# A change to a kernel

A Trainium2 kernel in raw Bass for eight cores. Each change is traced through the code before it is run; then its result is given, and at the end why.

## The inputs

From the reference program:

~~~python
D_MODEL = 1024
BATCH = 1
SEQ = 1024
DEPTH = 1
CHUNK = 64
D_MIX = D_MODEL
HG_WIDTH = D_MIX // 2
DA_WIDTH = D_MIX - HG_WIDTH
HG_HEADS = 4
HG_DK = HG_WIDTH // HG_HEADS
HG_DV = HG_DK
DA_HEADS = 4
DA_DV = DA_WIDTH // DA_HEADS
DA_DH = DA_DV // 2
Q_BLOCK = 128
HG_Q_COLS = HG_HEADS * HG_DK
HG_F_COLS = HG_HEADS * HG_DK
HG_I_COLS = HG_HEADS * HG_DV
HG_G_COLS = HG_HEADS * HG_DV
DA_Q_COLS = DA_HEADS * 2 * DA_DH
DA_K_COLS = DA_HEADS * 2 * DA_DH
DA_V_COLS = DA_HEADS * DA_DV
D_IN = HG_Q_COLS + HG_F_COLS + HG_I_COLS + HG_G_COLS + DA_Q_COLS + DA_K_COLS + DA_V_COLS
D_CAT = HG_HEADS * HG_DV + DA_HEADS * DA_DV
PEER_HEADS = 8
PEER_N_KEYS = 128
PEER_N_EXPERTS = PEER_N_KEYS * PEER_N_KEYS
PEER_D_KEY = 256
PEER_HALF = PEER_D_KEY // 2
PEER_TOPK = 16
TOKEN_BLOCK = 128
RMS_EPS = 1e-6
kernel_name = "hymba_hgrn2_diffattn_peer_block"
_drawn_inputs = setup_inputs
def setup_inputs(seed: int = 0) -> dict:
    key = jax.random.key(seed)
    ks = jax.random.split(key, 16)
    f32 = jnp.float32
    nrm = lambda k, shape, s: jax.random.normal(k, shape, f32) * s
    gain = lambda k, shape: 1.0 + 0.02 * jax.random.normal(k, shape, f32)
    return {
        "x": nrm(ks[0], (BATCH, SEQ, D_MODEL), 1.0),
        "norm_mix_w": gain(ks[1], (DEPTH, D_MODEL)),
        "w_in": nrm(ks[2], (DEPTH, D_MODEL, D_IN), D_MODEL ** -0.5),
        "hgrn_lb_param": nrm(ks[3], (DEPTH + 1, HG_HEADS * HG_DK), 0.5),
        "hgrn_norm_w": gain(ks[4], (DEPTH, HG_DV)),
        "diff_lambda": nrm(ks[5], (DEPTH, 4, DA_DH), 0.1),
        "diff_norm_w": gain(ks[6], (DEPTH, DA_DV)),
        "w_out": nrm(ks[7], (DEPTH, D_CAT, D_MODEL), D_CAT ** -0.5),
        "norm_ffn_w": gain(ks[8], (DEPTH, D_MODEL)),
        "peer_w_query": nrm(ks[9], (DEPTH, D_MODEL, PEER_HEADS * PEER_D_KEY), D_MODEL ** -0.5),
        "peer_sub_keys": nrm(ks[10], (DEPTH, PEER_HEADS, 2, PEER_N_KEYS, PEER_HALF), PEER_HALF ** -0.5),
        "peer_u": nrm(ks[11], (DEPTH, PEER_N_EXPERTS, D_MODEL), D_MODEL ** -0.5),
        "peer_v": nrm(ks[12], (DEPTH, PEER_N_EXPERTS, D_MODEL), 0.5),
        "norm_final_w": gain(ks[13], (D_MODEL,)),
    }
def setup_inputs(seed=0):
    import zlib
    import numpy as np
    out = dict(_drawn_inputs(seed))
    spreads = {}
    factors = {}
    for name, (base, spread) in spreads.items():
        noise = np.random.default_rng([zlib.crc32(name.encode()), seed]).standard_normal(out[name].shape)
        drawn = base * np.exp(spread * noise) if base else spread * noise
        out[name] = __import__('jax').numpy.asarray(drawn.astype(out[name].dtype))
    for name, factor in factors.items():
        out[name] = (out[name] * factor).astype(out[name].dtype)
    return out
~~~

## The kernel

This version passes the check below. Parts that the changes do not touch are left out, as marked.

~~~python
from contextlib import ExitStack
import concourse.bass as bass
import numpy as np
from concourse import mybir
F32 = mybir.dt.float32
F32R = mybir.dt.float32r
U32 = mybir.dt.uint32
ALU = mybir.AluOpType
ACT = mybir.ActivationFunctionType
AX_X = mybir.AxisListType.X
CORES = 8
P = 128
T = 1024
D = 1024
KD = D // P
TT = T // P
HEADS = 4
# ... lines 18 to 21 left out
KEYS = 128
# ... lines 23 to 26 left out
RING = 8
# ... lines 28 to 30 left out
Q_, F_, I_, G_, DQ_, DK_, DV_ = range(7)
ORDER = (F_, Q_, I_, DQ_, DK_, G_, DV_)
GROUPS = [(s, g) for s in ORDER for g in (range(8) if s in (F_, I_, DK_, DV_) else range(1))]
GROUP = {sg: n for n, sg in enumerate(GROUPS)}
# ... lines 35 to 37 left out
def feature_tile(s, g):
    return (g % HEADS, g // HEADS) if s == F_ else (g // 2, g % 2)
def half(i):
    return slice(512 * i, 512 * (i + 1))
def group_bank(n):
    return F_BANKS[n] if n < 8 else (n - 6) % 3
def evacuator(n):
    return "dve" if GROUPS[n][0] in (F_, DK_) else "act"
def evacuated(n):
    return evacuator(n), sum(evacuator(m) == evacuator(n) for m in range(n + 1))
def spread(ap, axis, n):
    ap = ap.unsqueeze(axis)
    shape = list(ap.shape)
    shape[axis] = n
    return ap.broadcast_to(shape)
class Links:
    def __init__(self, eng, sem):
        self.eng, self.sem, self.n = eng, sem, 0
    def __call__(self, ins):
        self.n += 1
        ins.then_inc(self.sem, 1)
        self.eng.wait_ge(self.sem, self.n)
def build(nc, x_t, x_n, w_in, w_out, w_q, sub_t, uv, norm_mix, norm_ffn, norm_ffn_t, norm_fin, lb, hg_norm, da_norm, lam, cst,
          level_masks, key_mask, out):
    with ExitStack() as ctx:
        base = (nc.sbuf_base + 127) // 128 * 128
        def at(name, kb, shape, dt=F32):
            return nc.alloc_sbuf_tensor_at(name, shape, dt, offset=base + int(kb * 1024))
        def sem(name):
            return ctx.enter_context(nc.semaphore(name))
        PS = ctx.enter_context(nc.psum_tensor("PS", [P, 8, 512], F32))
        def bank(b):
            return PS[:, b, :]
        def flat(b, n=2):
            return PS[:, b:b + n, :].rearrange("p a b -> p (a b)")
        def tiles(b, n=1):
            return PS[:, b:b + n, :].rearrange("p a (b c) -> p (a b) c", c=P)
# ... lines 75 to 78 left out
        mix_w = at("mix_w", 3.25, [P, KD])
        lb_in = at("lb_in", 3.3125, [P, 2, HEADS])
# ... lines 81 to 88 left out
        h_ss, h_r, y_bias, y_r = (small[:, 56 + i:57 + i] for i in range(4))
        y_ss = small[:, 60:62]
        l_sum, l_rec, mx, nmx = (small[:, 64 + 8 * i:72 + 8 * i].rearrange("p (h c) -> p h c", c=2) for i in range(4))
        g_nmax, g_sum, g_rec = (small[:, 96 + 8 * i:104 + 8 * i] for i in range(3))
# ... lines 93 to 99 stand in the diff
        SQ = at("SQ", 172, [P, KD, T])
        SSQ = at("SSQ", 164, [P, T])
        F, DK = at("F", 128, [P, HEADS, T]), at("DK", 128, [P, HEADS, T])
        INP, DV = at("INP", 144, [P, TT, 512]), at("DV", 144, [P, TT, 512])
        QRAW = at("QRAW", 204.5, [P, 512])
        Q, DQ, GATE = (at(n, 160 + 2 * i, [P, HEADS, P]) for i, n in enumerate(("Q", "DQ", "GATE")))
        LOGF, KOWN, STATE = (at(n, 166 + 2 * i, [P, HEADS, P]) for i, n in enumerate(("LOGF", "KOWN", "STATE")))
# ... lines 107 to 109 left out
        M = [at(f"M{i}", 199 + 4 * i, [P, 8, P]) for i in range(2)]
        PROD = [at(f"PROD{i}", 181 + 4 * i, [P, T - P]) for i in range(2)]
        KT = at("KT", 190, [P, TT - 1, 512])
        HGJ = at("HGJ", 172, [P, 512])
# ... lines 114 to 133 stand in the diff
        GEXP = at("GEXP", 164.5, [P, SLOTS])
        SU = [at(f"SU{i}", 188 + i, [P, 2, KEYS]) for i in range(2)]
        SU2 = at("SU2", 190, [P, 2, KEYS])
        CAND, CAND2 = at("CAND", 191, [P, TOPK * TOPK]), at("CAND2", 192, [P, TOPK * TOPK])
        EQ, EQ2 = at("EQ", 193, [P, 2, TOPK, TOPK]), at("EQ2", 195, [P, 2, TOPK, TOPK])
        TOPV, TOPI = at("TOPV", 197, [P, 2, TOPK]), at("TOPI", 197.25, [P, 2, TOPK], U32)
        TOPC, TOPP = at("TOPC", 197.5, [P, SLOTS]), at("TOPP", 198, [P, TOPK], U32)
# ... lines 141 to 154 stand in the diff
            sem(n) for n in ("xh", "xl", "sq_done", "ssq_done", "w_hi", "w_used"))
        w_lo = {"pool": sem("w_lo_pool"), "dve": sem("w_lo_dve")}
        rstd_out, q_raw, q_tr, q_own = (sem(n) for n in ("rstd_out", "q_raw", "q_tr", "q_own"))
        set_up, sum_done, root_done, rstd_ready, proj_done = (
            sem(n) for n in ("set_up", "sum_done", "root_done", "rstd_ready", "proj_done"))
        out_of = {"act": sem("evac_act"), "dve": sem("evac_dve")}
        lb_shift, lb_exp = sem("lb_shift"), sem("lb_exp")
        f_sig, f_ready, log_done, kt_ready, kt_tr, kt_out, state_done, state_out = (
            sem(n) for n in ("f_sig", "f_ready", "log_done", "kt_ready", "kt_tr", "kt_out", "state_done", "state_out"))
        hg_diff, hg_exp, hg_q, hg_k, hg_scores, hg_mask, hg_o, hg_root, hg_ready, gate_ready = (
            sem("hg_" + n) for n in ("diff", "exp", "q", "k", "scores", "mask", "o", "root", "ready", "gate"))
        at_s, at_max, at_exp, at_comb, at_tr, at_t, at_o, da_root, da_ready = (
            sem(n) for n in ("at_s", "at_max", "at_exp", "at_comb", "at_tr", "at_t", "at_o", "da_root", "da_ready"))
        wo_hi, wo_lo = sem("wo_hi"), [sem(f"wo_lo{part}") for part in range(2)]
        mt_tr, mt_hi, mt_lo, wo_done, h_ready, h_root, h_tr, hw_out, h_norm = (
            sem(n) for n in ("mt_tr", "mt_hi", "mt_lo", "wo_done", "h_ready", "h_root", "h_tr", "hw_out", "h_norm"))
        q_done, q_out, sc_done, sc_out, su_used, idx_ready, top_ready, g_exp, g_ready = (
            sem(n) for n in ("q_done", "q_out", "sc_done", "sc_out", "su_used", "idx_ready", "top_ready", "g_exp", "g_ready"))
        dot, diag, fma, y_half, y_sq, y_bias_ready, y_root, y_norm = (
            sem(n) for n in ("dot", "diag", "fma", "y_half", "y_sq", "y_bias_ready", "y_root", "y_norm"))
        y_ready = [sem(f"y_ready{i}") for i in range(2)]
        zeros_ready, warm, last_ready, v_last_in = (sem(n) for n in ("zeros_ready", "warm", "last_ready", "v_last_in"))
        act_own, dve_own = sem("act_own"), sem("dve_own")
# ... lines 178 to 191 left out
        def wait_all(eng, waits):
            for semaphore, count in waits:
                eng.wait_ge(semaphore, count)
        def w_free(c):
            before, k = c // KD - 1, c % KD
            if k == KD - 1:
                return proj_done, sum(GROUPS[n][0] in ORDER[:before + 1] for n in range(len(GROUPS)))
            return w_used, before * (KD - 1) + k + 1
        @block.sync
# ... lines 201 to 207 stand in the diff
                sp.dma_start(XRAW[:, k, half(0)], x_t[:, k, half(0)]).then_inc(x_in[k], 16)
            for k in range(KD):
                sp.dma_start(XRAW[:, k, half(1)], x_t[:, k, half(1)]).then_inc(x2_in[k], 16)
            for dst, src in ((consts[:, :], cst), (lb_in[:, :, :], lb), (lam_in[:, :, :], lam), (hg_gain[:, :], hg_norm),
                             (da_gain[:, :], da_norm), (ffn_col[:, :], norm_ffn_t)):
                sp.dma_start(dst, src).then_inc(consts_in, 16)
            for dst, src in ((masks[:, :, :], level_masks), (kmask[:, :], key_mask)):
                sp.dma_start(dst, src).then_inc(masks_in, 16)
# ... lines 216 to 252 stand in the diff
                    if group_bank(m) == group_bank(n):
                        who, count = evacuated(m)
                        pe.wait_ge(out_of[who], count)
                        return
            def project(s, g, between=None):
                n, sec = GROUP[s, g], ORDER.index(s) * KD
# ... lines 259 to 270 left out
            def turn_own(n, b):
                pe.wait_ge(q_raw, n + 1)
                for h in range(HEADS):
                    mm = pe.transpose(tiles(b)[:, h, :], QRAW[:, h * P:(h + 1) * P], ident)
                mm.then_inc(q_tr, 1)
            pe.wait_ge(zeros_ready, 1)
            for _ in range(WARM_UP):
# ... lines 278 to 284 stand in the diff
                    elif j == 1:
                        pe.wait_ge(xl, k + 1)
# ... lines 287 to 293 stand in the diff
            def token_norms():
                pe.wait_ge(rstd_ready, 1)
                for t in range(TT):
                    mm = pe.matmul(tiles(6, 2)[:, t, :], rstd_col[:, 2 * t:2 * t + 1].broadcast_to([P, P]), ident,
                                   start=True, stop=True)
                mm.then_inc(sum_done, 1)
            for k in range(KD):
                pe.wait_ge(xl, KD + k + 1)
# ... lines 302 to 304 left out
            pe.wait_ge(consts_in, 16 * CONSTS)
# ... lines 306 to 312 left out
            def turn_keys(b):
                if b == 0:
                    pe.wait_ge(kt_ready, HEADS)
                elif b >= 4:
                    pe.wait_ge(kt_out, b - 3)
                for h in range(HEADS):
                    mm = pe.transpose(tiles(4 + b % 4)[:, h, :], F[:, h, (b + 1) * P:(b + 2) * P], ident)
# ... lines 320 to 331 left out
            who, count = evacuated(GROUP[I_, 7])
            pe.wait_ge(out_of[who], count)
            pe.wait_ge(kt_out, TT - 1)
            for h in range(HEADS):
                hs = slice(h * P, (h + 1) * P)
                for b in range(TT - 1):
                    mm = pe.matmul(tiles(3)[:, h, :], KT[:, b, hs], INP[:, b + 1, hs], start=b == 0, stop=b == TT - 2)
            mm.then_inc(state_done, 1)
            def hg_score(h):
# ... lines 341 to 344 left out
                if h >= 2:
                    pe.wait_ge(hg_mask, h - 1)
                for l in range(8):
                    k, q = (KL[p][:, l, :], QL[p][:, l + 1, :]) if l < LEVELS else (KOWN[:, h, :], Q[:, h, :])
                    mm = pe.matmul(tiles(4 + 2 * p, 2)[:, l, :], k, q, start=True, stop=True)
                mm.then_inc(hg_scores, 1)
            def hg_output(h):
                p, hs = h % 2, slice(h * P, (h + 1) * P)
                pe.wait_ge(hg_mask, h + 1)
                pe.wait_ge(state_out, 1)
                pe.matmul(tiles(3)[:, h, :], QL[p][:, 1, :], INP[:, 0, hs], start=True, stop=False)
                pe.matmul(tiles(3)[:, h, :], QL[p][:, 0, :], STATE[:, h, :], start=False, stop=True).then_inc(hg_o, 1)
            project(DK_, 0)
            turn_own(1, 7)
            hg_score(0)
            project(DK_, 1)
            pe.wait_ge(q_own, 2)
            hg_score(1)
            project(DK_, 2)
            hg_output(0)
            project(DK_, 3)
            hg_output(1)
            hg_score(2)
            project(DK_, 4)
            hg_score(3)
            project(DK_, 5)
            hg_output(2)
            project(DK_, 6)
            hg_output(3)
            project(DK_, 7)
            project(G_, 0)
            def att_scores(h):
                if h == 0:
                    who, count = evacuated(GROUP[DK_, 7])
                    pe.wait_ge(out_of[who], count)
                else:
                    pe.wait_ge(at_max, 2 * h)
                for i in range(2):
                    for c in range(2):
                        cs = slice(64 * c, 64 * c + 64)
                        mm = pe.matmul(bank(4 + 2 * c + i), DQ[cs, h, :], DK[cs, h, half(i)], start=True, stop=True)
                        if i == 1:
                            mm.then_inc(at_s, 1)
            def att_turn(h):
                pe.wait_ge(at_comb, h + 1)
                if h == 0:
                    pe.wait_ge(at_max, 2 * HEADS)
                elif h >= 2:
                    pe.wait_ge(at_t, h - 1)
                for j in range(TT):
                    mm = pe.transpose(tiles(4 + 2 * (h % 2), 2)[:, j, :], P0[h][:, j * P:(j + 1) * P], ident)
                mm.then_inc(at_tr, 1)
# ... lines 397 to 404 left out
            for h in range(HEADS):
                mm = pe.transpose(tiles(4)[:, h, :], HG[:, h * P:(h + 1) * P], ident)
            mm.then_inc(mt_tr, 1)
            who, count = evacuated(GROUP[DV_, 7])
            pe.wait_ge(out_of[who], count)
            for h in range(HEADS):
                pe.wait_ge(at_t, h + 1)
                for j in range(TT):
                    mm = pe.matmul(tiles(3)[:, h, :], AT[h][:, j, :], DV[:, j, h * P:(h + 1) * P], start=j == 0,
                                   stop=j == TT - 1)
            mm.then_inc(at_o, 1)
            def project_out(part):
                pe.wait_ge(mt_hi, part + 1)
                for i in range(2):
                    pe.wait_ge(wo_hi, 2 * part + i + 1)
                    pe.wait_ge(wo_lo[part], i + 1)
# ... lines 421 to 427 stand in the diff
                        mm = pe.matmul(bank(i), MTL[:, k, :], WOH[part][:, j, half(i)], start=False, stop=k == KD - 1)
                    if part == 1:
                        mm.then_inc(wo_done, 1)
            project_out(0)
            pe.wait_ge(da_ready, 1)
            for h in range(HEADS):
                mm = pe.transpose(tiles(5)[:, h, :], DA[:, h * P:(h + 1) * P], ident)
            mm.then_inc(mt_tr, 1)
            project_out(1)
            for i in range(2):
                pe.wait_ge(h_ready, i + 1)
                for k in range(4 * i, 4 * i + 4):
                    mm = pe.transpose(tiles(4 + i)[:, k % 4, :], H[:, k * P:(k + 1) * P], ident)
                mm.then_inc(h_tr, 1)
            def queries(h):
                if h % 2 == 0:
                    pe.wait_ge(wq_in[h // 2], 16)
                if h >= 2:
                    pe.wait_ge(q_out, h - 1)
                for a in range(2):
                    ms = slice((h % 2) * 256 + a * P, (h % 2) * 256 + (a + 1) * P)
                    for k in range(KD):
                        if h == 0 and a == 0 and k % 4 == 0:
                            pe.wait_ge(hw_out, k // 4 + 1)
# ... lines 452 to 464 stand in the diff
                    for i in range(2):
                        pe.matmul(bank(2 + i), ident, H[:, half(i)], start=True, stop=False)
                pe.wait_ge(diag, n + 1)
                if n == SLOTS - 1:
                    pe.wait_ge(v_last_in, 16)
                for i in range(2):
                    mm = pe.matmul(bank(2 + i), DIAG[n % 4][:, :], UV[n % RING][:, D + i * 512:D + (i + 1) * 512],
# ... lines 472 to 481 left out
        def _(act):
            link = Links(act, act_own)
            def split(c):
                act.wait_ge(w_raw_in[c % KD], 16 * (c // KD + 1))
                if c >= KD:
                    act.wait_ge(*w_free(c))
                act.copy(WH[:, c % KD, :], WRAW[:, c % KD, :]).then_inc(w_hi, 1)
# ... lines 489 to 491 left out
            def take(s, g):
                n = GROUP[s, g]
                act.wait_ge(proj_done, n + 1)
                dst = {I_: INP[:, g, :], DV_: DV[:, g, :], G_: GATE[:, :, :].rearrange("p h e -> p (h e)"), Q_: QRAW[:, :],
                       DQ_: QRAW[:, :]}[s]
                link(act.activation(dst, bank(group_bank(n)), ACT.Silu if s == G_ else ACT.Copy,
                                    scale=rstd_col[:, 2 * g:2 * g + 1]))
                act.sem_inc(out_of["act"], 1)
                if s in (Q_, DQ_):
                    act.sem_inc(q_raw, 1)
            def take_own(n, dst, b, scale):
                act.wait_ge(q_tr, n + 1)
                act.activation(dst[:, :, :], tiles(b), ACT.Copy, scale=scale).then_inc(q_own, 1)
            act.wait_ge(set_up, 1)
            act.activation(spare[:, 0:1], zero, ACT.Square)
            act.wait_ge(mix_in, 16)
# ... lines 508 to 517 stand in the diff
            act.wait_ge(sum_done, 2)
            act.copy(rstd[:, :], flat(6)).then_inc(rstd_out, 1)
            act.wait_ge(lb_shift, 1)
            act.activation(lb_t, lb_t, ACT.Exp).then_inc(lb_exp, 1)
            act.activation(lam_t, lam_t, ACT.Exp).then_inc(lb_exp, 1)
            def forget(h):
                who, count = evacuated(GROUP[F_, HEADS + h])
                act.wait_ge(out_of[who], count)
# ... lines 526 to 532 left out
            act.wait_ge(f_ready, HEADS)
            act.activation(LOGF[:, :, :], LOGF[:, :, :], ACT.Ln).then_inc(log_done, 1)
            def take_keys(b):
                act.wait_ge(kt_tr, b + 1)
                act.copy(KT[:, b, :], bank(4 + b % 4)).then_inc(kt_out, 1)
# ... lines 538 to 548 left out
            split_section(DK_)
# ... lines 550 to 557 left out
            act.activation(STATE[:, :, :], tiles(3), ACT.Copy, scale=-1.0).then_inc(state_out, 1)
            decay(2)
            decay(3)
            act.wait_ge(hg_o, HEADS)
            for h in range(HEADS):
                ins = act.activation(HGJ[:, h * P:(h + 1) * P], tiles(3)[:, h, :], ACT.Square, accum_out=hg_ss[:, h:h + 1])
            link(ins)
            act.activation(hg_r, hg_ss, ACT.Sqrt, bias=eps, scale=1.0 / P).then_inc(hg_root, 1)
# ... lines 566 to 568 left out
            def probabilities(h):
                for c, dst in enumerate((P0[h], P1[h % 2])):
                    act.wait_ge(at_max, 2 * h + c + 1)
                    act.activation(dst[:, :], dst[:, :], ACT.Exp, bias=nmx[:, h, c:c + 1], scale=0.125,
                                   accum_out=l_sum[:, h, c:c + 1]).then_inc(at_exp, 1)
            def take_turned(h):
                act.wait_ge(at_tr, h + 1)
# ... lines 576 to 587 stand in the diff
            for g in range(4):
                take(DV_, 4 + g)
                take_turned(g)
                if g == 1:
# ... lines 592 to 594 left out
            act.copy(MTH[:, 0:4, :], tiles(4)).then_inc(mt_hi, 1)
            act.wait_ge(at_o, 1)
            for h in range(HEADS):
                ins = act.activation(DAJ[:, h * P:(h + 1) * P], tiles(3)[:, h, :], ACT.Square, accum_out=da_ss[:, h:h + 1])
            link(ins)
            act.activation(da_r, da_ss, ACT.Sqrt, bias=eps, scale=1.0 / P).then_inc(da_root, 1)
            act.wait_ge(mt_tr, 2)
            act.copy(MTH[:, 4:8, :], tiles(5)).then_inc(mt_hi, 1)
            act.wait_ge(h_ready, 2)
            link(act.activation(JUNK[0][:, :], H[:, :], ACT.Square, accum_out=h_ss))
            act.activation(h_r, h_ss, ACT.Sqrt, bias=eps, scale=1.0 / D).then_inc(h_root, 1)
            def queries(h):
# ... lines 607 to 609 left out
                act.copy(QT[h % 2][:, :, :], tiles(4 + h % 2)[:, 0:2, :]).then_inc(q_out, 1)
# ... lines 611 to 615 left out
                act.activation(SU[h % 2][:, :, :], tiles(6 + h % 2)[:, 0:2, :], ACT.Copy, scale=h_r).then_inc(sc_out, 1)
# ... lines 617 to 621 left out
            def slot(n):
# ... lines 623 to 627 left out
                link(act.activation(COEF[:, ns], GELU[:, ns], ACT.Copy, scale=GW[:, ns]))
                if n >= 4:
                    act.wait_ge(fma, n - 3)
                act.activation(DIAG[n % 4][:, :], ident, ACT.Copy, scale=COEF[:, ns]).then_inc(diag, 1)
# ... lines 632 to 635 left out
            act.activation(YJ[:, half(0)], bank(2), ACT.Square, accum_out=y_ss[:, 0:1]).then_inc(y_sq, 1)
            act.wait_ge(fma, SLOTS)
            link(act.activation(YJ[:, half(1)], bank(3), ACT.Square, accum_out=y_ss[:, 1:2]))
            act.wait_ge(y_bias_ready, 1)
            act.activation(y_r, y_ss[:, 1:2], ACT.Sqrt, bias=y_bias, scale=1.0 / D).then_inc(y_root, 1)
            act.wait_ge(y_norm, 1)
            act.activation(Y[:, half(0)], Y[:, half(0)], ACT.Copy, scale=y_r).then_inc(y_ready[0], 1)
        @block.vector
        def _(dve):
            link = Links(dve, dve_own)
            dve.memset(SSQ[:, 0:P], 0.0).then_inc(zeros_ready, 1)
            dve.memset(zero, 0.0)
# ... lines 648 to 655 stand in the diff
                low_tokens(k, 1)
                if k:
                    dve.wait_ge(sq_done, k + 1)
                    if k == 1:
# ... lines 660 to 665 left out
            dve.wait_ge(consts_in, 16 * CONSTS)
            link(dve.tensor_tensor(lb_t[:, 0:4], lb_in[:, 0, :], lb_in[:, 1, :], ALU.max))
            link(dve.tensor_tensor(lb_t[:, 4:8], lb_in[:, 1, :], lb_t[:, 0:4], ALU.subtract))
            link(dve.tensor_tensor(lb_t[:, 0:4], lb_in[:, 0, :], lb_t[:, 0:4], ALU.subtract))
            for r in range(2):
                link(dve.tensor_tensor(lam_in[:, 2 * r, :], lam_in[:, 2 * r, :], lam_in[:, 2 * r + 1, :], ALU.mult))
# ... lines 672 to 676 left out
            link(dve.tensor_scalar(da_gain[:, :], da_gain[:, :], 1.0 - LAMBDA_INIT, None, ALU.mult))
# ... lines 678 to 680 left out
            def split_section(s):
                for k in DVE_CHUNKS:
                    dve.wait_ge(w_hi, ORDER.index(s) * KD + k + 1)
                    dve.tensor_tensor(WL[:, k, :], WRAW[:, k, :], WH[:, k, :].bitcast(F32), ALU.subtract
                                      ).then_inc(w_lo["dve"], 1)
            def take(s, g):
                n = GROUP[s, g]
                dve.wait_ge(proj_done, n + 1)
                h, ts = feature_tile(s, g)
                dst = (F if s == F_ else DK)[:, h, half(ts)]
                dve.tensor_tensor(dst, bank(group_bank(n)), rstd[:, half(ts)], ALU.mult).then_inc(out_of["dve"], 1)
# ... lines 692 to 698 left out
            link(dve.tensor_tensor(lbs, lb_t[:, 0:4], one_lb, ALU.mult))
            link(dve.tensor_scalar(one_lb, lbs, -1.0, 1.0, ALU.mult, ALU.add))
            link(dve.tensor_tensor(lams, lam_t[:, 0:1], lam_t[:, 1:2], ALU.subtract))
            link(dve.tensor_scalar(lams, lams, LAMBDA_INIT, None, ALU.add))
            split_section(I_)
            for h in range(HEADS):
                dve.wait_ge(f_sig, h + 1)
                link(dve.tensor_scalar(F[:, h, :], F[:, h, :], one_lb[:, h:h + 1], lbs[:, h:h + 1], ALU.mult, ALU.add))
                dve.tensor_copy(LOGF[:, h, :], F[:, h, 0:P])
                dve.tensor_scalar(KOWN[:, h, :], F[:, h, 0:P], -1.0, 1.0, ALU.mult, ALU.add).then_inc(f_ready, 1)
                prod = PROD[h % 2]
                dve.memset(prod[:, 0:1], 1.0)
                link(dve.tensor_tensor_scan(prod[:, 1:T - P], F[:, h, P:T - 1], zero.broadcast_to([P, T - P - 1]), 1.0,
                                            ALU.mult, ALU.add))
                dve.scalar_tensor_tensor(out=F[:, h, P:T], in0=F[:, h, P:T], scalar=1.0, in1=prod[:, :],
                                         op0=ALU.subtract, op1=ALU.mult).then_inc(kt_ready, 1)
            def differences(h):
# ... lines 716 to 722 left out
                for l in range(LEVELS):
                    m = 64 >> l
                    view = b.rearrange("p (a m) -> p a m", m=2 * m)
                    ins = dve.tensor_tensor(d[:, 1 + l, :].rearrange("p (a m) -> p a m", m=2 * m), view,
                                            view[:, :, m - 1:m].broadcast_to([P, P // (2 * m), 2 * m]), ALU.subtract)
                link(ins)
                dve.scalar_tensor_tensor(out=d[:, :, :], in0=d[:, :, :], scalar=-1.0, in1=d[:, :, :], op0=ALU.mult,
                                         op1=ALU.min).then_inc(hg_diff, 1)
            def decayed_queries(h):
# ... lines 732 to 734 left out
                else:
                    dve.wait_ge(kt_ready, HEADS)
                dve.tensor_tensor(QL[h % 2][:, :, :], E[h % 2][:, :, :], spread(Q[:, h, :], 1, 8), ALU.mult).then_inc(hg_q, 1)
            def mask(h):
# ... lines 739 to 742 left out
                link(dve.tensor_tensor(M[p][:, :, :], tiles(4 + 2 * p, 2), masks[:, :, :], ALU.mult))
                dve.reduce_sum(QL[p][:, 1, :], M[p][:, :, :].rearrange("p l t -> p t l"), AX_X).then_inc(hg_mask, 1)
# ... lines 745 to 747 left out
            split_section(DK_)
            dve.wait_ge(masks_in, 32)
# ... lines 750 to 753 left out
            take(DK_, 0)
            mask(0)
            take(DK_, 1)
            differences(2)
            mask(1)
            take(DK_, 2)
            decayed_queries(2)
            differences(3)
            take(DK_, 3)
            decayed_queries(3)
            mask(2)
            take(DK_, 4)
            mask(3)
            take(DK_, 5)
            take(DK_, 6)
            split_section(G_)
            take(DK_, 7)
# ... lines 771 to 774 left out
            for h in range(HEADS):
                ins = dve.scalar_tensor_tensor(out=HG[:, h * P:(h + 1) * P], in0=tiles(3)[:, h, :], scalar=hg_r[:, h:h + 1],
                                               in1=GATE[:, h, :], op0=ALU.mult, op1=ALU.mult)
            ins.then_inc(hg_ready, 1)
            def maxima(h):
                for c, dst in enumerate((P0[h], P1[h % 2])):
                    dve.wait_ge(at_s, 2 * h + c + 1)
                    link(dve.tensor_tensor_reduce(out=dst[:, :], in0=flat(4 + 2 * c), in1=kmask[:, :], op0=ALU.add,
                                                  op1=ALU.max, scale=1.0, scalar=LOWEST, accum_out=mx[:, h, c:c + 1]))
                    dve.tensor_scalar(nmx[:, h, c:c + 1], mx[:, h, c:c + 1], -0.125, None, ALU.mult).then_inc(at_max, 1)
            def combine(h):
                dve.wait_ge(at_exp, 2 * h + 2)
                link(dve.reciprocal(l_rec[:, h, :], l_sum[:, h, :]))
                link(dve.tensor_scalar(l_rec[:, h, 1:2], l_rec[:, h, 1:2], lams, None, ALU.mult))
                link(dve.tensor_scalar(P1[h % 2][:, :], P1[h % 2][:, :], l_rec[:, h, 1:2], None, ALU.mult))
                ins = dve.scalar_tensor_tensor(out=P0[h][:, :], in0=P0[h][:, :], scalar=l_rec[:, h, 0:1], in1=P1[h % 2][:, :],
                                               op0=ALU.mult, op1=ALU.subtract)
# ... lines 792 to 794 left out
            for h in range(1, HEADS):
                maxima(h)
                combine(h - 1)
            combine(HEADS - 1)
            def low_mixed(part):
                dve.wait_ge(mt_hi, part + 1)
                ks = slice(4 * part, 4 * part + 4)
# ... lines 802 to 808 stand in the diff
            link(dve.reciprocal(da_r, da_r))
            for h in range(HEADS):
                ins = dve.scalar_tensor_tensor(out=DA[:, h * P:(h + 1) * P], in0=tiles(3)[:, h, :], scalar=da_r[:, h:h + 1],
# ... lines 812 to 818 stand in the diff
            for i in range(2):
                dve.wait_ge(h_tr, i + 1)
                dve.tensor_tensor(HWT[:, 4 * i:4 * i + 4, :], tiles(4 + i), spread(ffn_col[:, 4 * i:4 * i + 4], 2, P),
                                  ALU.mult).then_inc(hw_out, 1)
# ... lines 823 to 825 left out
            link(dve.scalar_tensor_tensor(out=N2[:, :], in0=H[:, :], scalar=h_r, in1=ffn_w[:, :], op0=ALU.mult,
                                          op1=ALU.mult))
            def top16(src, src2, vals, idx):
                for s, v in zip(src, vals):
                    ins = dve.max(v[:, 0:8], s)
                link(ins)
                for s, s2, v in zip(src, src2, vals):
# ... lines 833 to 836 left out
                for s, v, i in zip(src, vals, idx):
# ... lines 838 to 843 left out
            def keys_at(places, n, width, shift):
# ... lines 845 to 850 left out
                link(dve.tensor_tensor(eq2, eq, spread(KEYF[:, :, 0:width], 2, n), ALU.mult))
                link(dve.reduce_sum(KSUM[:, :, 0:n], eq2, AX_X))
            def first_picks():
# ... lines 854 to 867 left out
                dve.scalar_tensor_tensor(out=IDX[:, 0:n], in0=KSUM[:, 0, 0:n], scalar=float(KEYS), in1=KSUM[:, 1, 0:n],
                                         op0=ALU.mult, op1=ALU.add).then_inc(idx_ready, 1)
            def picks(h):
# ... lines 871 to 883 left out
                dve.tensor_scalar(g_nmax[:, h:h + 1], TOPC[:, h * TOPK:h * TOPK + 1], -1.0, None, ALU.mult
# ... lines 885 to 887 left out
                dve.scalar_tensor_tensor(out=IDX[:, h * TOPK + new:(h + 1) * TOPK], in0=KSUM[:, 0, new:], scalar=float(KEYS),
                                         in1=KSUM[:, 1, new:], op0=ALU.mult, op1=ALU.add).then_inc(idx_ready, 1)
                if h == PEER_HEADS - 1:
                    link(dve.scalar_tensor_tensor(out=LAST_F[:, :], in0=KSUM[:, 0, TOPK - 1:], scalar=float(KEYS),
                                                  in1=KSUM[:, 1, TOPK - 1:], op0=ALU.mult, op1=ALU.add))
                    dve.tensor_scalar(LAST[:, 0:1], LAST_F[:, :], 2.0, None, ALU.mult)
                    dve.tensor_scalar(LAST[:, 1:2], LAST_F[:, :], 2.0, 1.0, ALU.mult, ALU.add).then_inc(last_ready, 1)
                dve.wait_ge(g_exp, h + 1)
                link(dve.reciprocal(g_rec[:, h:h + 1], g_sum[:, h:h + 1]))
                link(dve.tensor_scalar(GW[:, hs], GEXP[:, hs], g_rec[:, h:h + 1], None, ALU.mult))
                dve.sem_inc(g_ready, 1)
            def slot(n):
                dve.wait_ge(uv_in[n % RING], 16 * (n // RING + 1))
                if n >= 2:
                    dve.wait_ge(dot, n - 1)
                dve.scalar_tensor_tensor(out=JUNK[n % 2][:, :], in0=UV[n % RING][:, 0:D], scalar=1.0, in1=N2[:, :],
                                         op0=ALU.mult, op1=ALU.mult, accum_out=DOT[:, n:n + 1]).then_inc(dot, 1)
            for what, n in peer_steps():
                if what == "picks":
# ... lines 907 to 912 stand in the diff
            dve.wait_ge(y_root, 1)
            dve.reciprocal(y_r, y_r).then_inc(y_norm, 1)
            dve.wait_ge(y_norm, 1)
            dve.scalar_tensor_tensor(out=Y[:, half(1)], in0=bank(3), scalar=y_r, in1=fin_w[:, half(1)], op0=ALU.mult,
                                     op1=ALU.mult).then_inc(y_ready[1], 1)
        @block.gpsimd
        def _(pool):
            def split_section(s):
                for k in range(KD):
                    if s == F_ or k not in DVE_CHUNKS:
                        pool.wait_ge(w_hi, ORDER.index(s) * KD + k + 1)
                        pool.tensor_tensor(WL[:, k, :], WRAW[:, k, :], WH[:, k, :].bitcast(F32), ALU.subtract
                                           ).then_inc(w_lo["pool"], 1)
            def decayed_keys(h):
# ... lines 927 to 930 left out
                pool.tensor_tensor(KL[h % 2][:, :, :], E[h % 2][:, 1:8, :], spread(KOWN[:, h, :], 1, LEVELS), ALU.mult
                                   ).then_inc(hg_k, 1)
            for s in (F_, Q_, I_, DQ_, DK_):
                split_section(s)
            for h in range(HEADS):
                decayed_keys(h)
            split_section(G_)
            split_section(DV_)
            who, count = evacuated(GROUP[G_, 0])
            pool.wait_ge(out_of[who], count)
# ... lines 941 to 947 stand in the diff
                if n == 0:
                    pool.wait_ge(idx_ready, 1)
                elif n == TOPK // 2 or n % TOPK == 0:
                    pool.wait_ge(idx_ready, n // TOPK + 2)
                if n >= RING:
                    pool.wait_ge(fma, n - RING + 1)
                if n < SLOTS - 1:
                    pool.indirect_dma_start(UV[n % RING][:, :], None, uv, bass.IndirectOffsetOnAxis(ap=IDX[:, n:n + 1], axis=0)
                                            ).then_inc(uv_in[n % RING], 16)
                else:
                    pool.wait_ge(last_ready, 1)
                    single = uv.rearrange("e (a d) -> (e a) d", a=2)
                    for i, arrived in enumerate((uv_in[n % RING], v_last_in)):
                        pool.indirect_dma_start(UV[n % RING][:, i * D:(i + 1) * D], None, single,
                                                bass.IndirectOffsetOnAxis(ap=LAST[:, i:i + 1], axis=0)).then_inc(arrived, 16)
def kernel(x, norm_mix_w, w_in, hgrn_lb_param, hgrn_norm_w, diff_lambda, diff_norm_w, w_out, norm_ffn_w,
           peer_w_query, peer_sub_keys, peer_u, peer_v, norm_final_w):
    import concourse.bacc as bacc
# ... lines 966 to 971 stand in the diff
    level_masks = np.zeros((P, 8, P), np.float32)
    for l in range(LEVELS):
        m = 64 >> l
        same = t[:, None] // (2 * m) == t[None, :] // (2 * m)
        level_masks[:, l] = same & (t[None, :] % (2 * m) >= m) & (t[:, None] % (2 * m) < m)
    level_masks[:, 7] = np.eye(P)
# ... lines 978 to 985 stand in the diff
        "norm_ffn": everywhere(norm_ffn_w[0]), "norm_fin": everywhere(norm_final_w),
        "lb": np.ascontiguousarray(np.asarray(hgrn_lb_param).reshape(2, HEADS, P).transpose(2, 0, 1)),
        "hg_norm": everywhere(hgrn_norm_w[0]), "da_norm": everywhere(diff_norm_w[0]),
        "lam": everywhere(diff_lambda[0]), "cst": cst.astype(np.float32), "level_masks": level_masks,
    }
    ins = []
    for c in range(CORES):
        own, before = x[c * P:(c + 1) * P], c * P
        laid = np.concatenate([own, x[:before][::-1], np.zeros((T - P - before, D), np.float32)])
        key_mask = np.zeros((P, T), np.float32)
        key_mask[:CHUNK, CHUNK:P] = HIDDEN
        key_mask[:, P + before:] = HIDDEN
        ins.append(dict(same_for_all, x_t=rows(laid.T), x_n=np.ascontiguousarray(own), key_mask=key_mask))
    nc = bacc.Bacc("TRN2", target_bir_lowering=False, num_devices=CORES)
    args = {n: nc.dram_tensor(n, a.shape, F32, kind="ExternalInput").ap() for n, a in ins[0].items()}
    out = nc.dram_tensor("out", (P, D), F32, kind="ExternalOutput").ap()
    build(nc, **args, out=out)
    r = run_bass_kernel_spmd(nc, ins, core_ids=list(range(CORES)))
    return np.concatenate([r.results[c]["out"] for c in range(CORES)]).reshape(1, T, D)
~~~

## The check

Each version is built for the chip and then run in the instruction-level simulator with its race detector on. The run must end, and the outputs must be finite and agree with the reference within bounds. A version can fail by a data race, a semaphore race, a deadlock, NaN or inf, wrong values, a read of memory that it has not written, or a refusal by the build. The simulator fills memory that was never written with NaN and refuses most reads of bytes that still belong to an earlier tile.

## Change 1, to the kernel above

~~~diff
--- before.py
+++ after.py
@@ -93,7 +93,7 @@
         masks = at("masks", 4, [P, 8, P])
         kmask = at("kmask", 8, [P, T])
         rstd = at("rstd", 12, [P, T])
-        XH, XL = at("XH", 16, [P, KD, T], F32R), at("XL", 48, [P, KD, T], F32R)
+        XH, XL = at("XH", 16, [P, 2, KD, 512], F32R), at("XL", 48, [P, 2, KD, 512], F32R)
         WH, WL = at("WH", 80, [P, KD, 512], F32R), at("WL", 96, [P, KD, 512], F32R)
         WRAW = at("WRAW", 112, [P, KD, 512])
         XRAW = at("XRAW", 128, [P, KD, T])
@@ -114,20 +114,20 @@
         P0 = [at(f"P0{h}", 172 + 4 * h, [P, T]) for h in range(HEADS)]
         P1 = [at(f"P1{i}", 188 + 4 * i, [P, T]) for i in range(2)]
         AT = [at(f"AT{h}", 128 + 4 * h, [P, TT, P]) for h in range(HEADS)]
-        DAJ = at("DAJ", 188, [P, 512])
+        DAJ = at("DAJ", 192, [P, 512])
         HG, DA = at("HG", 166, [P, 512]), at("DA", 162, [P, 512])
-        MTH, MTL = at("MTH", 168, [P, KD, P], F32R), at("MTL", 192, [P, KD, P], F32R)
-        WO = [at(f"WO{i}", 16 + 32 * i, [P, KD, T]) for i in range(2)]
-        WOL = [at(f"WOL{i}", 16 + 32 * i, [P, KD, T], F32R) for i in range(2)]
+        MTH, MTL = at("MTH", 168, [P, KD, P], F32R), at("MTL", 188, [P, KD, P], F32R)
+        WO = [at(f"WO{i}", 16 + 32 * i, [P, KD, 512]) for i in range(2)]
+        WOL = [at(f"WOL{i}", 16 + 32 * i, [P, KD, 512], F32R) for i in range(2)]
         WOH = [at(f"WOH{i}", kb, [P, 4, D], F32R) for i, kb in enumerate((112, 80))]
         H, N2 = at("H", 128, [P, D]), at("N2", 132, [P, D])
         JUNK = [at(f"JUNK{i}", 136 + 4 * i, [P, D]) for i in range(2)]
-        XN, ffn_w, fin_w = (at(n, 144 + 4 * i, [P, D]) for i, n in enumerate(("XN", "ffn_w", "fin_w")))
+        XN, ffn_w, fin_w = (at(n, kb, [P, D]) for kb, n in ((196, "XN"), (200, "ffn_w"), (144, "fin_w")))
         HWT = at("HWT", 156, [P, KD, P])
-        WQ = [at(f"WQ{i}", kb, [P, KD, 512]) for i, kb in enumerate((96, 172, 112, 80))]
-        SUB = at("SUB", 8, [P, 16, P])
-        QT = [at(f"QT{i}", 4 + i, [P, 2, P]) for i in range(2)]
-        DIAG = [at(f"DIAG{i}", 6 + i / 2, [P, P]) for i in range(4)]
+        WQ = [at(f"WQ{i}", kb, [P, KD, 512]) for i, kb in enumerate((96, 172, 32, 64))]
+        SUB = [at(f"SUB{i}", kb, [P, 8, P]) for i, kb in enumerate((12, 4))]
+        QT = [at(f"QT{i}", 8 + i, [P, 2, P]) for i in range(2)]
+        DIAG = [at(f"DIAG{i}", 10 + i / 2, [P, P]) for i in range(4)]
         IDX = at("IDX", 160, [P, SLOTS], U32)
         GW, DOT, COEF = (at(n, 160.5 + i / 2, [P, SLOTS]) for i, n in enumerate(("GW", "DOT", "COEF")))
         GELU = at("GELU", 164, [P, SLOTS])
@@ -141,14 +141,15 @@
         KEYF, ABU = at("KEYF", 198.25, [P, 2, TOPK]), at("ABU", 198.5, [P, 2, TOPK], U32)
         ABF, KSUM = at("ABF", 198.75, [P, 2, TOPK]), at("KSUM", 199, [P, 2, TOPK])
         LAST_F, LAST = at("LAST_F", 199.25, [P, 1]), at("LAST", 199.3125, [P, 2], U32)
-        UV = [at(f"UV{i}", 16 + 8 * i, [P, 2 * D]) for i in range(RING)]
-        Y, YJ = at("Y", 80, [P, D]), at("YJ", 84, [P, D])
+        UV = [at(f"UV{i}", kb, [P, 2 * D]) for i, kb in enumerate((16, 24, 48, 56, 80, 88, 112, 120))]
+        Y, YJ = at("Y", 96, [P, D]), at("YJ", 100, [P, D])
         x2_in = [sem(f"x2_in{k}") for k in range(KD)]
-        mix_in, consts_in, masks_in, x_own_in, sub_in, out_done = (
-            sem(n) for n in ("mix_in", "consts_in", "masks_in", "x_own_in", "sub_in", "out_done"))
+        mix_in, consts_in, masks_in, x_own_in, fin_in, out_done = (
+            sem(n) for n in ("mix_in", "consts_in", "masks_in", "x_own_in", "fin_in", "out_done"))
         x_in = [sem(f"x_in{k}") for k in range(KD)]
         w_raw_in = [sem(f"w_raw_in{k}") for k in range(KD)]
-        wo_in = sem("wo_in")
+        wo_in = [sem(f"wo_in{i}") for i in range(2)]
+        sub_in = [sem(f"sub_in{i}") for i in range(2)]
         wq_in = [sem(f"wq_in{i}") for i in range(4)]
         uv_in = [sem(f"uv_in{i}") for i in range(RING)]
         xh, xl, sq_done, ssq_done, w_hi, w_used = (
@@ -201,7 +202,7 @@
         def _(sp):
             def load_w(c):
                 s, k = ORDER[c // KD], c % KD
-                sp.dma_start(WRAW[:, k, :], w_in[:, k, s * 512:(s + 1) * 512]).then_inc(w_raw_in[k], 16)
+                sp.dma_start(WRAW[:, k, :], w_in[:, s, k, :]).then_inc(w_raw_in[k], 16)
             sp.dma_start(mix_w[:, :], norm_mix).then_inc(mix_in, 16)
             for k in range(KD):
                 load_w(k)
@@ -216,37 +217,41 @@
             for c in range(KD, 7 * KD):
                 wait_all(sp, low_parts(c - KD))
                 load_w(c)
+            sp.wait_ge(hg_mask, HEADS)
+            for dst, src in ((XN, x_n), (ffn_w, norm_ffn)):
+                sp.dma_start(dst[:, :], src).then_inc(x_own_in, 16)
+            sp.dma_start(SUB[1][:, :, :], sub_t[:, 1, :, :]).then_inc(sub_in[1], 16)
+            who, count = evacuated(GROUP[DK_, 7])
+            sp.wait_ge(out_of[who], count)
+            sp.dma_start(SUB[0][:, :, :], sub_t[:, 0, :, :]).then_inc(sub_in[0], 16)
             sp.wait_ge(proj_done, GROUP[DV_, 3] + 1)
             for i in range(2):
-                sp.dma_start(WO[i][:, :, 0:512], w_out[:, :, half(i)]).then_inc(wo_in, 16)
+                sp.dma_start(WO[i][:, :, :], w_out[:, i, :, :]).then_inc(wo_in[i], 16)
             sp.wait_ge(proj_done, len(GROUPS))
-            sp.dma_start(WQ[0][:, :, :], w_q[:, :, 0:512]).then_inc(wq_in[0], 16)
-            sp.wait_ge(at_tr, HEADS)
-            sp.dma_start(SUB[:, :, :], sub_t).then_inc(sub_in, 16)
+            for i in (0, 1, 2, 3):
+                if i == 1:
+                    sp.wait_ge(at_tr, HEADS)
+                sp.dma_start(WQ[i][:, :, :], w_q[:, i, :, :]).then_inc(wq_in[i], 16)
             sp.wait_ge(at_o, 1)
-            for dst, src in ((XN, x_n), (ffn_w, norm_ffn), (fin_w, norm_fin)):
-                sp.dma_start(dst[:, :], src).then_inc(x_own_in, 16)
-            for i in range(1, 4):
-                if i == 2:
-                    sp.wait_ge(wo_done, 2)
-                sp.dma_start(WQ[i][:, :, :], w_q[:, :, i * 512:(i + 1) * 512]).then_inc(wq_in[i], 16)
+            sp.dma_start(fin_w[:, :], norm_fin).then_inc(fin_in, 16)
             for i in range(2):
                 sp.wait_ge(y_ready[i], 1)
                 sp.dma_start(out[:, half(i)], Y[:, half(i)]).then_inc(out_done, 16)
             sp.wait_ge(out_done, 32)
         @block.tensor
         def _(pe):
-            def passes(k):
-                return ((WH[:, k, :], XH[:, k, :]), (WH[:, k, :], XL[:, k, :]), (WL[:, k, :], XH[:, k, :]))
+            def passes():
+                return (WH, XH), (WH, XL), (WL, XH)
             def product(n, k):
                 s, g = GROUPS[n]
-                for j, (w, x) in enumerate(passes(k)):
+                for j, (w, x) in enumerate(passes()):
                     first, last = k == 0 and j == 0, k == KD - 1 and j == 2
                     if s in (F_, DK_):
                         h, ts = feature_tile(s, g)
-                        mm = pe.matmul(bank(group_bank(n)), w[:, h * P:(h + 1) * P], x[:, half(ts)], start=first, stop=last)
+                        mm = pe.matmul(bank(group_bank(n)), w[:, k, h * P:(h + 1) * P], x[:, ts, k, :], start=first, stop=last)
                     else:
-                        mm = pe.matmul(bank(group_bank(n)), x[:, g * P:(g + 1) * P], w, start=first, stop=last)
+                        mm = pe.matmul(bank(group_bank(n)), x[:, g // 4, k, g % 4 * P:(g % 4 + 1) * P], w[:, k, :], start=first,
+                                       stop=last)
                 return mm
             def wait_bank(n):
                 for m in range(n - 1, -1, -1):
@@ -278,7 +283,7 @@
                 mm = pe.matmul(PS[:, 7, 0:P], SSQ[:, 0:P], SSQ[:, 0:P], start=True, stop=True)
             mm.then_inc(warm, 1)
             for k in range(KD):
-                for j, (w, x) in enumerate(passes(k)):
+                for j, (w, x) in enumerate(passes()):
                     if j == 0:
                         pe.wait_ge(w_hi, k + 1)
                         pe.wait_ge(xh, k + 1)
@@ -287,7 +292,7 @@
                     else:
                         wait_all(pe, low_parts(k))
                     for n in range(FIRST):
-                        mm = pe.matmul(bank(group_bank(n)), w[:, n * P:(n + 1) * P], x[:, half(0)],
+                        mm = pe.matmul(bank(group_bank(n)), w[:, k, n * P:(n + 1) * P], x[:, 0, k, :],
                                        start=k == 0 and j == 0, stop=k == KD - 1 and j == 2)
                         if k == KD - 1 and j == 2:
                             mm.then_inc(proj_done, 1)
@@ -421,7 +426,7 @@
                     for j in range(4):
                         k = 4 * part + j
                         pe.matmul(bank(i), MTH[:, k, :], WOH[part][:, j, half(i)], start=k == 0, stop=False)
-                        pe.matmul(bank(i), MTH[:, k, :], WOL[i][:, k, 0:512], start=False, stop=False)
+                        pe.matmul(bank(i), MTH[:, k, :], WOL[i][:, k, :], start=False, stop=False)
                     pe.wait_ge(mt_lo, part + 1)
                     for j in range(4):
                         k = 4 * part + j
@@ -452,13 +457,13 @@
                         mm = pe.matmul(tiles(4 + h % 2)[:, a, :], WQ[h // 2][:, k, ms], HWT[:, k, :], start=k == 0,
                                        stop=k == KD - 1)
                 mm.then_inc(q_done, 1)
-                if h == 0:
-                    pe.wait_ge(sub_in, 16)
+                if h % 4 == 0:
+                    pe.wait_ge(sub_in[h // 4], 16)
                 if h >= 2:
                     pe.wait_ge(sc_out, h - 1)
                 pe.wait_ge(q_out, h + 1)
                 for a in range(2):
-                    mm = pe.matmul(tiles(6 + h % 2)[:, a, :], QT[h % 2][:, a, :], SUB[:, 2 * h + a, :], start=True, stop=True)
+                    mm = pe.matmul(tiles(6 + h % 2)[:, a, :], QT[h % 2][:, a, :], SUB[h // 4][:, 2 * (h % 4) + a, :], start=True, stop=True)
                 mm.then_inc(sc_done, 1)
             def slot(n):
                 if n == 0:
@@ -508,10 +513,10 @@
             for k in range(KD):
                 split(k)
                 act.wait_ge(x_in[k], 16)
-                act.activation(XH[:, k, half(0)], XRAW[:, k, half(0)], ACT.Copy, scale=mix_w[:, k:k + 1]).then_inc(xh, 1)
+                act.activation(XH[:, 0, k, :], XRAW[:, k, half(0)], ACT.Copy, scale=mix_w[:, k:k + 1]).then_inc(xh, 1)
             for k in range(KD):
                 act.wait_ge(x2_in[k], 16)
-                act.activation(XH[:, k, half(1)], XRAW[:, k, half(1)], ACT.Copy, scale=mix_w[:, k:k + 1]).then_inc(xh, 1)
+                act.activation(XH[:, 1, k, :], XRAW[:, k, half(1)], ACT.Copy, scale=mix_w[:, k:k + 1]).then_inc(xh, 1)
                 act.activation(SQ[:, k, :], XRAW[:, k, :], ACT.Square).then_inc(sq_done, 1)
             act.wait_ge(sum_done, 1)
             act.activation(rstd_col, PS[:, 7, 0:16], ACT.Sqrt, bias=eps, scale=1.0 / D).then_inc(root_done, 1)
@@ -576,12 +581,13 @@
                 act.copy(AT[h][:, :, :], tiles(4 + 2 * (h % 2), 2)).then_inc(at_t, 1)
             def split_out(part):
                 if part == 0:
-                    act.wait_ge(wo_in, 32)
                     wait_all(act, low_parts(7 * KD - 1))
                 else:
                     act.wait_ge(proj_done, len(GROUPS))
                 for i in range(2):
-                    act.copy(WOH[part][:, :, half(i)], WO[i][:, 4 * part:4 * part + 4, 0:512]).then_inc(wo_hi, 1)
+                    if part == 0:
+                        act.wait_ge(wo_in[i], 16)
+                    act.copy(WOH[part][:, :, half(i)], WO[i][:, 4 * part:4 * part + 4, :]).then_inc(wo_hi, 1)
             for g in range(4):
                 take(DV_, g)
                 probabilities(g)
@@ -648,8 +654,8 @@
             dve.memset(eps, EPS).then_inc(set_up, 1)
             def low_tokens(k, i):
                 dve.wait_ge(xh, i * KD + k + 1)
-                dve.scalar_tensor_tensor(out=XL[:, k, half(i)], in0=XRAW[:, k, half(i)], scalar=mix_w[:, k:k + 1],
-                                         in1=XH[:, k, half(i)].bitcast(F32), op0=ALU.mult, op1=ALU.subtract).then_inc(xl, 1)
+                dve.scalar_tensor_tensor(out=XL[:, i, k, :], in0=XRAW[:, k, half(i)], scalar=mix_w[:, k:k + 1],
+                                         in1=XH[:, i, k, :].bitcast(F32), op0=ALU.mult, op1=ALU.subtract).then_inc(xl, 1)
             for k in range(KD):
                 low_tokens(k, 0)
             for k in range(KD):
@@ -802,7 +808,7 @@
                 dve.tensor_tensor(MTL[:, ks, :], tiles(4 + part), MTH[:, ks, :].bitcast(F32), ALU.subtract).then_inc(mt_lo, 1)
             for i in range(2):
                 dve.wait_ge(wo_hi, 2 + i + 1)
-                dve.tensor_tensor(WOL[i][:, 4:8, 0:512], WO[i][:, 4:8, 0:512], WOH[1][:, :, half(i)].bitcast(F32),
+                dve.tensor_tensor(WOL[i][:, 4:8, :], WO[i][:, 4:8, :], WOH[1][:, :, half(i)].bitcast(F32),
                                   ALU.subtract).then_inc(wo_lo[1], 1)
             low_mixed(0)
             dve.wait_ge(da_root, 1)
@@ -812,7 +818,7 @@
                                                in1=da_gain[:, :], op0=ALU.mult, op1=ALU.mult)
             ins.then_inc(da_ready, 1)
             low_mixed(1)
-            dve.wait_ge(x_own_in, 48)
+            dve.wait_ge(x_own_in, 32)
             for i in range(2):
                 dve.wait_ge(wo_done, i + 1)
                 dve.tensor_tensor(H[:, half(i)], bank(i), XN[:, half(i)], ALU.add).then_inc(h_ready, 1)
@@ -907,6 +913,7 @@
                     picks(n)
                 elif what == "slot":
                     slot(n)
+            dve.wait_ge(fin_in, 16)
             dve.wait_ge(y_sq, 1)
             dve.tensor_scalar(y_bias, y_ss[:, 0:1], 1.0 / D, EPS, ALU.mult, ALU.add).then_inc(y_bias_ready, 1)
             dve.tensor_tensor(Y[:, half(0)], bank(2), fin_w[:, half(0)], ALU.mult)
@@ -941,7 +948,7 @@
             pool.tensor_tensor(GATE[:, :, :], GATE[:, :, :], spread(hg_gain[:, :], 1, HEADS), ALU.mult).then_inc(gate_ready, 1)
             for i in range(2):
                 pool.wait_ge(wo_hi, i + 1)
-                pool.tensor_tensor(WOL[i][:, 0:4, 0:512], WO[i][:, 0:4, 0:512], WOH[0][:, :, half(i)].bitcast(F32), ALU.subtract
+                pool.tensor_tensor(WOL[i][:, 0:4, :], WO[i][:, 0:4, :], WOH[0][:, :, half(i)].bitcast(F32), ALU.subtract
                                    ).then_inc(wo_lo[0], 1)
             pool.wait_ge(wo_done, 2)
             for n in range(SLOTS):
@@ -966,6 +973,8 @@
     from concourse.bass_utils import run_bass_kernel_spmd
     def rows(a):
         return np.ascontiguousarray(np.asarray(a).reshape(-1, P, a.shape[-1]).transpose(1, 0, 2))
+    def columns(a):
+        return np.ascontiguousarray(rows(a).reshape(P, KD, -1, 512).transpose(0, 2, 1, 3))
     def everywhere(a):
         return np.ascontiguousarray(np.broadcast_to(np.asarray(a), (P,) + a.shape))
     t = np.arange(P)
@@ -978,8 +987,8 @@
     cst = np.concatenate([np.eye(P), np.ones((P, P)), np.broadcast_to(np.arange(TOPK), (P, TOPK))], axis=1)
     x = np.asarray(x)[0]
     same_for_all = {
-        "w_in": rows(w_in[0]), "w_out": rows(w_out[0]), "w_q": rows(peer_w_query[0]),
-        "sub_t": np.ascontiguousarray(np.asarray(peer_sub_keys)[0].reshape(16, KEYS, P).transpose(2, 0, 1)),
+        "w_in": columns(w_in[0]), "w_out": columns(w_out[0]), "w_q": columns(peer_w_query[0]),
+        "sub_t": np.ascontiguousarray(np.asarray(peer_sub_keys)[0].reshape(16, KEYS, P).transpose(2, 0, 1).reshape(P, 2, 8, KEYS)),
         "uv": np.concatenate([np.asarray(peer_u)[0], np.asarray(peer_v)[0]], axis=1),
         "norm_mix": np.ascontiguousarray(np.asarray(norm_mix_w)[0].reshape(KD, P).T),
         "norm_ffn_t": np.ascontiguousarray(np.asarray(norm_ffn_w)[0].reshape(KD, P).T),
~~~

### Trace

1. The hunks, in order.
- XH and XL go from [P, KD, T] to [P, 2, KD, 512] at the same 16 and 48 KB.
- DAJ and MTL move; WO and WOL become [P, KD, 512]; XN, ffn_w, fin_w, WQ[2..3], SUB (now two), QT and DIAG move.
- UV, Y and YJ move. `x_own_in` now covers two loads; `fin_in`, `wo_in[2]` and `sub_in[2]` are new.
- SP: `load_w` indexes a new layout, XN, ffn_w and SUB load earlier, and WQ[1..3] load earlier.
- PE: `passes()` returns whole tensors, with new indices in `product` and the first loop; WOL and SUB indices change.
- ACT and DVE: XH and XL writes, per-half `wo_in`, WOL slices, `x_own_in` 32, `fin_in`. Pool: WOL slices.
- Host: `columns` and the `sub_t` reshape.

2. Host layouts. `rows` gives (P, 8, cols). `columns` reshapes to (P, 8, cols/512, 512) and transposes to (P, cols/512, 8, 512). For w_in, 3584/512 = 7 sections, so `w_in[:, s, k, :]` is the old `w_in[:, k, s*512:(s+1)*512]`. w_out gives 2 halves and w_q gives 4 blocks, so `w_out[:, i, :, :]` and `w_q[:, i, :, :]` are [P, 8, 512], as are their tiles. sub_t goes from (P, 16, 128) to (P, 2, 8, 128). Old row 2h+a becomes block h//4, row 2(h%4)+a: h = 5, a = 1 is row 11 = 8 + 3, read as `SUB[1][:, 3, :]`. All agree.

3. XH indexing. ACT writes `XH[:, 0, k, :]` and `XH[:, 1, k, :]`; DVE writes `XL[:, i, k, :]` with the same i, k. PE reads `x[:, ts, k, :]` for features and `x[:, g // 4, k, g % 4 * P:...]` for tokens. g = 0 is half 0 columns 0-127; g = 5 is half 1 columns 128-255, token 640; g = 7 ends at 1024. The first loop reads `x[:, 0, k, :]` under the same xh and xl counts. The body of `project` is left out; it is unchanged text, so whether it calls `passes` cannot be read, but `product` and the first loop are the printed users. Operands stay F32R in SBUF, with 512 contiguous columns moving.

4. WO over XH. XH half 0 is 16-32 KB, half 1 is 32-48; XL half 0 is 48-64, half 1 is 64-80. WO[0] is 16-32 and WO[1] 48-64, loaded after `proj_done >= GROUP[DV_, 3] + 1`. DV is the last section and its groups 4-7 have g//4 = 1, so only 32-48 and 64-80 remain in use. The Trainium skill's page on TensorE says matmuls start and complete in program order, so that count covers all earlier half-0 reads. Closed.

5. `wo_in[i]`. ACT waits for 16 on each i before its copy in part 0; part 1 follows on ACT. Pool reads WO[i] after `wo_hi >= i + 1`, DVE after `wo_hi >= 3 + i`; each implies the load of that half. Pool writes rows 0:4 in place, after ACT's copy of those rows; ACT's part 1 reads rows 4:8, which are disjoint. Each semaphore has one DMA, so no mixed completion can meet the wait.

6. WQ. WQ[0] at 96-112 (WL), WQ[2] at 32-48 and WQ[3] at 64-80 follow `proj_done = len(GROUPS)`, which ends the reads of WL and both half-1 blocks. WQ[1] at 172-188 lies over P0[0..3]. Is P0 still read after `at_tr >= 4`? Its last reader is the transpose in `att_turn(3)`, which carries the fourth at_tr, and `combine` writes P0 before at_comb. Closed. WO[0] and WO[1] end at 32 and 64, so WQ[2] and WQ[3] touch neither.

7. UV. Slots are 16-32, 48-64, 80-96 and 112-128. Pool waits `wo_done >= 2`, after the last WOL and WOH matmuls; the Pool and DVE reads feeding them happen earlier through wo_lo. No slot meets WQ at 32-48, 64-80, 96-112 or 172-188, so gathers may run beside the queries. Y and YJ at 96-104 lie over WQ[0], read only by `queries(0)` and `queries(1)`; the writes to Y and YJ come at the end of the slots, behind q_done and fma from the in-order PE. Closed.

8. SP's new early loads. After `hg_mask >= 4`, XN goes to 196-200, ffn_w to 200-204 and SUB[1] to 4-8. SUB[1] covers masks, last read by the multiply in `mask(3)`, which is linked before the `reduce_sum` that carries hg_mask. XN and ffn_w cover M[0] at 199-203 and the start of M[1] at 203-207; that `reduce_sum` is M's last read. KT at 190-204 is read by the state matmuls, ahead of every `hg_score` on PE, and `mask(3)` consumes scores from the fourth. Closed for these.

9. Could QL lie in 196-204, where `hg_output(3)` still reads after hg_mask reaches 4? The allocation of E, QL and KL is left out. The printed `decayed_queries` waits `kt_ready` in one branch, which fits an overlap with PROD at 181-189 rather than the region above 196. KL is read only in `hg_score`, before hg_mask 4. Nothing printed puts QL there; this stays a point not provable from the text.

10. SUB[0] at 12-16 covers rstd. SP waits `out_of["dve"]` for DK group 7, the sixteenth DVE evacuation, whose multiply is rstd's last printed read. QT at 8-10 and DIAG at 10-12 cover kmask, last read in `maxima(3)`. QT follows query products that need hw_out, issued by DVE well after `maxima(3)`, whose link waits for completion. DIAG is later still. PE waits `sub_in[0]` at h = 0 and `sub_in[1]` at h = 4, 16 each. Closed.

11. Tail of XN and ffn_w. P1 ends at 196, so no probability touches XN. `x_own_in` gets 2 × 16 = 32, the count DVE waits for before reading XN; ffn_w is read later by the N2 instruction. EQ2 at 195-197 and TOPV from 197 overwrite XN, by DVE itself, after the H sums have passed through h_ready, h_tr and the linked N2. fin_w at 144-148 covers DV and loads after at_o; DVE waits `fin_in` 16 before its first printed use of fin_w.

12. MTL at 188-192 is over P1[0], last used in `combine(2)` on DVE, before `low_mixed(0)` on the same engine and behind the links of `combine(3)`. DAJ at 192-194 is over P1[1]; ACT writes it after at_o, which follows at_comb 4 through the transposes. Later SU at 188-190 overwrites MTL from ACT: it evacuates score products that PE issues after `project_out(1)`, so MTL is read by then. CAND2 and EQ over DAJ follow DVE's da_root wait.

13. Deadlock? SP now stops on hg_mask 4, then on DK 7. The DV weight loads come before those waits in SP's queue and need only G's splits. DVE's order is `mask(3)`, `split_section(G_)`, `take(DK_, 7)`; neither needs WO, XN or SUB. ACT's `split_out(0)` needs WO, which needs only DV group 3. At the end WQ[1] needs at_tr 4, which needs no WQ, and fin_w needs at_o, which needs no WQ either. No cycle.

14. The riskiest new access is the XN and ffn_w load right after hg_mask 4; `sp.wait_ge(hg_mask, HEADS)` closes it against M, KT and KL, with QL's place the only residue. No fault was found in layouts, counts or lifetimes. The forecast is a pass.

Verdict before the run: it passes the check (chance of passing: 88 in 100).

### Result

The version passed the check. It also gave the right result on a Trainium2 chip.

## Why change 1 passed

A near version failed with a data race:

~~~text
RaceCondition: Single-core race (core 0)
WRITE(P11_96) without proper synchronization with prior op WRITE(XN_116) that updates x_own_in to 16, but this WRITE only waited on x_own_in >= 0. The prior op is SDMA packets on HWDGE queue of SP (qSPDynamicHW) engines 0,1,2,3,4,5,6,7,8,9,10,11,12,13,14,15 (#81 on engine 0).
Prior Instruction I-337 :  SP DMACopy wait:S[hg_mask]>=4 out=[dt.float32@XN_116_set:[[1024, 128], [1, 1024]]] in=[dt.float32@x_n_set:[[1024, 128], [1, 1024]]] queue=qSPDynamicHW mode=Copy oob_is_err=True cce_op=AluOpType.bypass single_packet=False ant_dge_precooked=True  update:S[x_own_in]+=16
[cut]
~~~

From that version to this one:

~~~diff
--- before.py
+++ after.py
@@ -123,5 +123,5 @@
         H, N2 = at("H", 128, [P, D]), at("N2", 132, [P, D])
         JUNK = [at(f"JUNK{i}", 136 + 4 * i, [P, D]) for i in range(2)]
-        XN, ffn_w, fin_w = (at(n, 195.75 + 4 * i, [P, D]) for i, n in enumerate(("XN", "ffn_w", "fin_w")))
+        XN, ffn_w, fin_w = (at(n, kb, [P, D]) for kb, n in ((196, "XN"), (200, "ffn_w"), (144, "fin_w")))
         HWT = at("HWT", 156, [P, KD, P])
         WQ = [at(f"WQ{i}", kb, [P, KD, 512]) for i, kb in enumerate((96, 172, 32, 64))]
@@ -222,5 +222,4 @@
                 sp.dma_start(dst[:, :], src).then_inc(x_own_in, 16)
             sp.dma_start(SUB[1][:, :, :], sub_t[:, 1, :, :]).then_inc(sub_in[1], 16)
-            sp.dma_start(fin_w[:, :], norm_fin).then_inc(fin_in, 16)
             who, count = evacuated(GROUP[DK_, 7])
             sp.wait_ge(out_of[who], count)
@@ -234,4 +233,6 @@
                     sp.wait_ge(at_tr, HEADS)
                 sp.dma_start(WQ[i][:, :, :], w_q[:, i, :, :]).then_inc(wq_in[i], 16)
+            sp.wait_ge(at_o, 1)
+            sp.dma_start(fin_w[:, :], norm_fin).then_inc(fin_in, 16)
             for i in range(2):
                 sp.wait_ge(y_ready[i], 1)
~~~

The easiest place to break was the early load of `XN` and `ffn_w`, issued by SP right after `sp.wait_ge(hg_mask, HEADS)`, with nothing that orders it against the later writes of `P1[1]`. `P1` is `at(f"P1{i}", 188 + 4 * i, [P, T])`, so `P1[1]` fills 192 to 196 KB, and DVE writes it in `maxima(1)` with no wait on `x_own_in`. What keeps the version right is the placement `(196, "XN"), (200, "ffn_w"), (144, "fin_w")`: `XN` starts exactly where `P1[1]` ends.

The near version used `195.75 + 4 * i`, so `XN` covered 195.75 to 199.75, sharing 0.25 KB with `P1[1]`. Its message names that pair: the write of `P11_96` waited only for `x_own_in >= 0`, while DMA I-337 into `XN_116`, held only by `S[hg_mask]>=4`, was unordered with it. The rule comes from the code and the message: where tiles placed at fixed addresses share bytes, a compute engine's write that follows a DMA's write to those bytes must be ordered after the DMA's completion, for example by a wait on the DMA's semaphore.

`fin_w` moved too, from 203.75 KB to 144 KB, over `INP` and `DV`. There its load must follow the last `DV` matmul, which `sp.wait_ge(at_o, 1)` gives.

The trace in hindsight. The forecast was right. Step 11 decided it with "P1 ends at 196, so no probability touches XN": 188 + 4 + 4 = 196, the boundary the near version crossed by 0.25 KB. Step 14 ranked the hg_mask wait first; that wait orders the load after earlier readers, but it does not protect against the later `P1[1]` writes, which only the address does.

Step 7 gives four ranges, which hold all eight 8 KB buffers of `UV`, so its numbers stand. Step 9 has one wrong number: `PROD[1]` starts at 185 KB and holds 896 floats, 3.5 KB, so `PROD` ends at 188.5 KB and not at 189. Nothing in the trace turns on that half KB.

Step 9 rested on left-out allocations of QL; the simulator pass shows no race there. Step 3 noted the unseen body of `project`; the right values settle that doubt.

To carry over. When a DMA into a fixed-address tile is moved earlier, check in KB the end of each neighbouring tile written after the new issue point, as well as the readers that finished before it.
